# A change to a kernel

A Trainium2 kernel in Tile for eight cores. Each change is traced through the code before it is run; then its result is given, and at the end why.

## The inputs

From the reference program:

~~~python
D_MODEL = 1024
BATCH = 1
SEQ = 256
DEPTH = 2
N_ATTN = (DEPTH + 1) // 2
N_LRU = DEPTH // 2
N_DENSE = (DEPTH + 1) // 2
N_MOE = DEPTH // 2
N_HEADS = 8
HEAD_DIM = D_MODEL // N_HEADS // 2
V_DIM = 2 * HEAD_DIM
Q_BLOCK = 128
SCALE = HEAD_DIM ** -0.5
NEG_INF = -1e30
NUM_BUCKETS = 32
MAX_EXACT = NUM_BUCKETS // 2
MAX_DISTANCE = 128
D_RNN = 1280
N_LRU_BLOCKS = 10
LRU_BLOCK = D_RNN // N_LRU_BLOCKS
CONV_WIDTH = 4
LRU_C = 8.0
D_FF = 2816
N_EXPERTS = 8
TOP_K = 2
D_FF_EXPERT = 3584
NORM_EPS = 1e-6
SUBLN_EPS = 1e-5
kernel_name = "hybrid_diffattn_rglru_moe"
~~~

The reference program's inputs, by name, type and shape, before any split over the cores:

~~~text
x: bfloat16 [1, 256, 1024]
norm_mix: bfloat16 [2, 1024]
norm_ffn: bfloat16 [2, 1024]
norm_final: bfloat16 [1024]
rel_bias: bfloat16 [32, 8]
attn_w_qkv: bfloat16 [1, 1024, 3072]
attn_w_o: bfloat16 [1, 1024, 1024]
attn_lambda_q1: bfloat16 [1, 64]
attn_lambda_k1: bfloat16 [1, 64]
attn_lambda_q2: bfloat16 [1, 64]
attn_lambda_k2: bfloat16 [1, 64]
attn_subln: bfloat16 [1, 128]
lru_w_in: bfloat16 [1, 1024, 2560]
lru_conv_w: bfloat16 [1, 4, 1280]
lru_conv_b: bfloat16 [1, 1280]
lru_gate_a_w: bfloat16 [1, 10, 128, 128]
lru_gate_a_b: bfloat16 [1, 1280]
lru_gate_x_w: bfloat16 [1, 10, 128, 128]
lru_gate_x_b: bfloat16 [1, 1280]
lru_lambda: bfloat16 [1, 1280]
lru_w_out: bfloat16 [1, 1280, 1024]
ffn_w_gate: bfloat16 [1, 1024, 2816]
ffn_w_up: bfloat16 [1, 1024, 2816]
ffn_w_down: bfloat16 [1, 2816, 1024]
moe_router: bfloat16 [1, 1024, 8]
moe_w_gate: bfloat16 [1, 8, 1024, 3584]
moe_w_up: bfloat16 [1, 8, 1024, 3584]
moe_w_down: bfloat16 [1, 8, 3584, 1024]
~~~

## The kernel

This version passes the check below. Parts that the changes do not touch are left out, as marked.

~~~python
import math
import ml_dtypes
import numpy as np
import concourse.bass as bass
from concourse import mybir
f32 = mybir.dt.float32
f16 = mybir.dt.float16
bf = mybir.dt.bfloat16
i32 = mybir.dt.int32
u32 = mybir.dt.uint32
AF = mybir.ActivationFunctionType
ALU = mybir.AluOpType
AX = mybir.AxisListType
ET = mybir.EngineType
ALL = [list(range(8))]
DEPTH = 3
W8 = ("core_a", "core_b", "hbm")
PAIR = ("core_a", "core_b")
AG = "R p f -> S p R f"
def input_shard_spec():
    return {
        "rel_bias": (None, W8),
        "norm_ffn": (None, W8),
        "norm_final": (W8,),
        "attn_w_o": (None, None, W8),
        "ffn_w_gate": (None, None, W8),
        "ffn_w_up": (None, None, W8),
        "ffn_w_down": (None, W8, None),
        "lru_w_out": (None, None, W8),
        "moe_router": (None, W8, None),
        "moe_w_gate": (None, None, None, PAIR),
        "moe_w_up": (None, None, None, PAIR),
        "moe_w_down": (None, None, PAIR, None),
    }
def _bucket_onehot():
    m = np.arange(384)
    n = 255 - m
    nn = np.maximum(n, 0)
    nf = np.maximum(nn, 1).astype(np.float32)
    large = 16 + (np.log(nf / np.float32(16)) / np.float32(math.log(8.0)) * np.float32(16)).astype(np.int32)
    large = np.minimum(large, 31)
    b = np.where(n < 0, 32, np.where(nn < 16, nn, large))
    oh = np.zeros((33, 384), ml_dtypes.bfloat16)
    oh[b, m] = 1.0
    return oh
def _gather(tc, pairs):
    with tc.collective(replica_groups=ALL, shared_outs=[e for e, _ in pairs], sems=len(pairs)) as cc:
        sems = cc.sems
        incs = [cc.remote_dma_broadcast_einops(e, m, remote_sem=s, repeat=AG) for (e, m), s in zip(pairs, sems)]
        for (e, _), s, i in zip(pairs, sems, incs):
            cc.wait_inc(s, i, acquire=[e])
def _alltoall(tc, pairs):
    with tc.collective(replica_groups=ALL, shared_outs=[e for e, _ in pairs], sems=len(pairs)) as cc:
        sems = cc.sems
        incs = [cc.remote_dma_broadcast_einops(e, m, remote_sem=s, rearrange="R p S f -> S p R f") for (e, m), s in zip(pairs, sems)]
        for (e, _), s, i in zip(pairs, sems, incs):
            cc.wait_inc(s, i, acquire=[e])
def kernel(tc, ins, outs, tap=None):
    with tc.manual_schedule(engines={ET.PE, ET.Activation, ET.DVE, ET.SP, ET.Pool}):
        _body(tc, ins, outs, tap)
def _body(tc, ins, outs, tap):
    nc = tc.nc
    S, V, A, T, G = nc.sync, nc.vector, nc.scalar, nc.tensor, nc.gpsimd
    out = outs[0]
    def stt(o, i0, sc, i1, op0, op1, **k):
        return V.scalar_tensor_tensor(out=o, in0=i0, scalar=sc, in1=i1, op0=op0, op1=op1, **k)
    def dump(pool, ap, n):
        ob = pool.tile([128, n], bf, name="ob")
        V.tensor_copy(ob[:], ap)
        S.dma_start(out=out[0:128, 0:n], in_=ob[:])
    NT = [4 if l % 2 == 0 else 3 for l in range(8)]
    wgm, wum, wdm = {}, {}, {}
    DEP = mybir.DependencyInfo(mybir.DependencyClass.Sync, mybir.DependencyReason.DATA)
    issued = []
    def bulk(o, i, gate=None):
        d = S.dma_start(out=o, in_=i)
        if gate is not None:
            tc.add_manual_dep(d.ins, gate.ins.name, DEP, reason="behind an exchange")
        if len(issued) >= DEPTH:
            tc.add_manual_dep(d.ins, issued[-DEPTH].ins.name, DEP, reason="shallow queue")
        issued.append(d)
    pending = []
    def pump(n, gate=None):
        for j in range(min(n, len(pending))):
            bulk(*pending.pop(0), gate=gate if j < DEPTH else None)
    def load_expert(pool, l):
        e = par_s + l if l % 2 == 0 else l - par_s
        st = par_s * 3 if l % 2 == 0 else par_s * 4
        n = NT[l] * 128
        g = 0 if l == 7 else l
        wgm[l] = pool.tile([128, 8, n], bf, name="wgm%d" % l, tag="wgm%d" % g)
        wum[l] = pool.tile([128, 8, n], bf, name="wum%d" % l, tag="wum%d" % g)
        wdm[l] = pool.tile([128, NT[l], 1024], bf, name="wdm%d" % l, tag="wdm%d" % g)
        for w, nm in ((wgm, "moe_w_gate"), (wum, "moe_w_up")):
            src = ins[nm][0, bass.ds(e, 1), :, bass.ds(st * 128, n)].rearrange("e (k p) f -> p (e k) f", p=128)
            for q in range(2):
                pending.append((w[l][:, 4 * q:4 * q + 4, :], src[:, 4 * q:4 * q + 4, :]))
        src = ins["moe_w_down"][0, bass.ds(e, 1), bass.ds(st * 128, n), :].rearrange("e (k p) f -> p (e k) f", p=128)
        for q in range(0, NT[l], 2):
            w = min(2, NT[l] - q)
            pending.append((wdm[l][:, q:q + w, :], src[:, q:q + w, :]))
    with tc.sbuf_pool(name="keep", bufs=1) as keep, tc.psum_pool(name="jp", bufs=1) as jp:
        wz = keep.tile([128, 512], bf, name="wz")
        V.memset(wz[:], 0.0)
        jk = jp.tile([128, 512], f32, name="jk")
        def warm(n):
            for _ in range(n):
                T.matmul(jk[:], lhsT=wz[:, 0:128], rhs=wz[:], start=True, stop=True)
        NEARLY = 5
        with tc.sbuf_pool(name="pre", bufs=1) as pre:
            idf = keep.tile([128, 128], f32, name="idf")
            G.memset(idf[:], 1.0)
            G.affine_select(out=idf[:], in_=idf[:], pattern=[[-1, 128]], compare_op=ALU.is_equal, fill=0.0, base=0, channel_multiplier=1)
            rbv = pre.tile([33, 1], bf, name="rbv")
            V.memset(rbv[32:33, :], -1e30)
            onef = keep.tile([128, 128], f32, name="onef")
            V.memset(onef[:], 1.0)
            oneb = keep.tile([128, 128], bf, name="oneb")
            V.memset(oneb[:], 1.0)
            n05 = keep.tile([128, 2], f32, name="n05")
            V.memset(n05[:], -0.5)
            idb = keep.tile([128, 128], bf, name="idb")
            V.tensor_copy(idb[:], idf[:])
            idh = keep.tile([128, 128], f16, name="idh")
            V.tensor_copy(idh[:], idf[:])
            io = keep.tile([128, 512], f16, name="io")
            G.iota(io[:], pattern=[[1, 512]], base=0, channel_multiplier=0, allow_small_or_imprecise_dtypes=True)
            iof = keep.tile([128, 8], f32, name="iof")
            G.iota(iof[:], pattern=[[1, 8]], base=0, channel_multiplier=0, allow_small_or_imprecise_dtypes=True)
            tri = keep.tile([128, 128], bf, name="tri")
            G.memset(tri[:], 1.0)
            G.affine_select(out=tri[:], in_=tri[:], pattern=[[1, 128]], compare_op=ALU.is_gt, fill=0.0, base=0, channel_multiplier=-1)
            ohd = nc.inline_tensor(_bucket_onehot())
            oh = pre.tile([33, 384], bf, name="oh")
            x_sb = keep.tile([128, 2, 1024], bf, name="x_sb", tag="x3all")
            rows0 = pre.tile([8, 128], bf, name="rows0")
# ... lines 137 to 147 left out
            wqkv = pre.tile([128, 8, 3, 128], bf, name="wqkv")
# ... lines 149 to 151 left out
            rows = pre.tile([20, 128], bf, name="rows")
            lam4 = pre.tile([1, 4, 64], bf, name="lam4")
# ... lines 154 to 158 left out
            cols0 = pre.tile([128, 8], f32, name="cols0")
            cols = keep.tile([128, 20], f32, name="cols")
            x1T = pre.tile([128, 256], f32, name="x1T")
            x2T = pre.tile([128, 256], f32, name="x2T")
            oT_all = pre.tile([128, 8, 256], f16, name="oT_all", tag="xa")
            xall_f = pre.tile([128, 8, 256], f16, name="xall_f", tag="xb")
            sall_f = pre.tile([128, 8, 2], f32, name="sall_f")
            sall_l = pre.tile([128, 8, 2], f32, name="sall_l")
            dgc = pre.tile([128, 2, 4, 128], f16, name="dgc")
            xpad = pre.tile([128, 2, 260], f16, name="xpad")
            norm_at = {}
            def finish_norm(pool, sall, tag):
                s2 = pool.tile([128, 2], f32, name="s2_" + tag)
                norm_at[tag] = V.tensor_reduce(out=s2[:], in_=sall.rearrange("p r h -> p h r"), axis=AX.X, op=ALU.add)
                V.tensor_scalar(out=s2[:], in0=s2[:], scalar1=1.0 / 1024, scalar2=1e-6, op0=ALU.mult, op1=ALU.add)
                r = pool.tile([128, 2], f32, name="r_" + tag)
                G.tensor_tensor(out=r[:], in0=s2[:], in1=n05[:], op=ALU.pow)
                return r
            def spread(pool, ps, r, tag):
                d = pool.tile([128, 2, 128], f32, name="d_" + tag)
                for h in range(2):
                    V.tensor_scalar_mul(d[:, h, :], idf[:], r[:, h:h + 1])
                for h in range(2):
                    T.matmul(ps[:, h * 128:(h + 1) * 128], lhsT=onef[:], rhs=d[:, h, :], start=True, stop=True)
            tl = keep.tile([128, 2], f32, name="tl")
            def preload(func):
                A.activation(tl[:, 0:1], onef[:, 0:1], func)
            def sumsq(pool, ps, xT, tag):
                sq = pool.tile([128, 256], bf, name="sq_" + tag)
                A.activation(sq[:], xT, AF.Square)
                for h in range(2):
                    T.matmul(ps[:, h:h + 1], lhsT=sq[:, h * 128:h * 128 + 128], rhs=oneb[:, 0:1], start=True, stop=True)
                st = pool.tile([128, 2], f32, name="st_" + tag)
                norm_at["st_" + tag] = V.tensor_copy(st[:], ps[:, 0:2])
                return st
            with tc.psum_pool(name="ps0", bufs=1) as ps0, tc.sbuf_pool(name="at", bufs=1) as at:
                warm(5)
                gp = ps0.tile([1, 384], f32, name="gp", tag="m")
                T.matmul(gp[:], lhsT=rbv[:], rhs=oh[:], start=True, stop=True)
                gb = at.tile([1, 384], bf, name="gb")
                V.tensor_copy(gb[:], gp[:])
                bias = at.tile([128, 384], bf, name="bias")
# ... lines 201 to 204 left out
                par_t = keep.tile([128, 1], f32, name="par_t")
                par = par_t[:]
                wo = pre.tile([128, 8, 128], bf, name="wo")
                bulk(wo[:], ins["attn_w_o"][0].rearrange("(k p) f -> p k f", p=128))
                wgu = [keep.tile([128, 8, 384], bf, name="wgu%d" % j, tag=("wgm5", "wum5")[j]) for j in range(2)]
# ... lines 210 to 212 left out
                wd = keep.tile([128, 3, 1024], bf, name="wd", tag="wdm5")
                bulk(wd[:, 0:2, :], ins["ffn_w_down"][0, 0:256, :].rearrange("(t p) f -> p t f", p=128))
                bulk(wd[0:96, 2, :], ins["ffn_w_down"][0, 256:352, :])
                win = pre.tile([128, 8, 4, 128], bf, name="win")
# ... lines 217 to 219 left out
                gxw = pre.tile([128, 2, 2, 128], bf, name="gxw")
                bulk(gxw[:, :, 0, :], ins["lru_gate_a_w"][0, bass.ds(blk0, 2)].rearrange("b p f -> p b f"))
                bulk(gxw[:, :, 1, :], ins["lru_gate_x_w"][0, bass.ds(blk0, 2)].rearrange("b p f -> p b f"))
                wout = pre.tile([128, 10, 128], bf, name="wout")
                bulk(wout[:], ins["lru_w_out"][0].rearrange("(k p) f -> p k f", p=128))
                gf1 = keep.tile([128, 128], bf, name="gf1")
                S.dma_start(out=gf1[:], in_=ins["norm_ffn"][1:2, :].to_broadcast([128, 128]))
                gfo = keep.tile([128, 128], bf, name="gfo")
                S.dma_start(out=gfo[:], in_=ins["norm_final"][:].unsqueeze(0).to_broadcast([128, 128]))
                S.dma_start(out=par, in_=pti[bass.ds(par_s, 1), :].to_broadcast([128, 1]))
                rt = pre.tile([128, 8], bf, name="rt")
# ... lines 231 to 233 left out
                ss = at.tile([128, 2], f32, name="ss")
                junk = at.tile([128, 2, 1024], bf, name="junk")
                pc = ps0.tile([128, 8], bf, name="pc", tag="m")
# ... lines 237 to 240 left out
                xT_ps = [ps0.tile([128, 4, 256], bf, name="xT_ps%d" % i) for i in range(2)]
                xgT = at.tile([128, 8, 256], f16, name="xgT")
# ... lines 243 to 246 left out
                t0 = at.tile([128, 2], f32, name="t0")
                V.tensor_scalar(out=t0[:], in0=ss[:], scalar1=1.0 / 1024, scalar2=1e-6, op0=ALU.mult, op1=ALU.add)
                r0 = at.tile([128, 2], f32, name="r0")
# ... lines 250 to 259 left out
                q_ps = [ps0.tile([128, 256], f32, name="q_ps%d" % t) for t in range(2)]
                qT = at.tile([128, 2, 256], f16, name="qT")
                for k in range(8):
                    T.matmul(q_ps[0][:], lhsT=wqkv[:, k, 0, :], rhs=xgT[:, k, :], start=k == 0, stop=k == 7)
                rB = ps0.tile([128, 256], f32, name="rB", tag="xT_ps0")
                spread(at, rB, r0, "a")
                lp = at.tile([1, 2, 64], f32, name="lp")
                V.tensor_tensor(out=lp[:], in0=lam4[:, 0::2, :], in1=lam4[:, 1::2, :], op=ALU.mult)
                ls = at.tile([1, 2], f32, name="ls")
                V.tensor_reduce(out=ls[:], in_=lp[:], axis=AX.X, op=ALU.add)
                le = at.tile([1, 2], f32, name="le")
                A.activation(le[:], ls[:], AF.Exp)
                rBs = at.tile([128, 256], f32, name="rBs")
# ... lines 273 to 277 left out
                v_ps = ps0.tile([128, 2, 128], f32, name="v_ps", tag="xT_ps1")
                v = at.tile([128, 2, 128], f16, name="v")
                for k in range(8):
                    T.matmul(v_ps[:, 0, :], lhsT=xgT[:, k, 0:128], rhs=wqkv[:, k, 2, :], start=k == 0, stop=k == 7)
                RNG = [(0, 128), (128, 384)]
                sc = ps0.tile([128, 2, 512], f32, name="sc")
# ... lines 284 to 290 left out
                nl = at.tile([1, 1], f32, name="nl")
                stt(nl[:], le[:, 1:2], -0.2, le[:, 0:1], ALU.add, ALU.subtract)
                nl_ps = ps0.tile([128, 1], f32, name="nl_ps", tag="m")
                T.matmul(nl_ps[:], lhsT=onef[0:1, :], rhs=nl[:], start=True, stop=True)
                nlb = at.tile([128, 1], f32, name="nlb")
                for k in range(8):
                    T.matmul(v_ps[:, 1, :], lhsT=xgT[:, k, 128:256], rhs=wqkv[:, k, 2, :], start=k == 0, stop=k == 7)
                mx = [at.tile([128, 2], f32, name="mx%d" % i) for i in range(2)]
                sm = [at.tile([128, 2], f32, name="sm%d" % i) for i in range(2)]
                p_sb = [at.tile([128, 2, hi - lo], f16, name="p_sb%d" % lo) for lo, hi in RNG]
                oT = at.tile([128, 256], f16, name="oT")
# ... lines 302 to 309 left out
                pc1 = ps0.tile([128, 20], bf, name="pc1", tag="m")
# ... lines 311 to 313 left out
                BL = [[0], [0, 1]]
                a_sb = [at.tile([128, 128 * (1 + q)], f16, name="a_sb%d" % q) for q in range(2)]
                aT = [at.tile([128, 1 + q, 128], f16, name="aT%d" % q) for q in range(2)]
                on = [at.tile([128, 128], f16, name="on%d" % q) for q in range(2)]
                oj = [at.tile([128, 128], f32, name="oj%d" % q) for q in range(2)]
                tmp = [{nm: at.tile([128, 1], f32, name="t_%s%d" % (nm, q)) for nm in ("rs", "cf", "e0", "so", "to", "ro")} for q in range(2)]
                warm(2)
                def mix(q):
                    s0, t_ = sm[q][:, 0:1], tmp[q]
                    V.reciprocal(t_["rs"][:], sm[q][:, 1:2])
                    stt(t_["cf"][:], s0, nlb[:], t_["rs"][:], ALU.mult, ALU.mult)
                    stt(a_sb[q][:], p_sb[q][:, 1, :], t_["cf"][:], p_sb[q][:, 0, :], ALU.mult, ALU.add)
                    stt(t_["e0"][:], s0, 1e-5 / 0.64, s0, ALU.mult, ALU.mult)
                    for b_ in BL[q]:
                        T.transpose(aT_ps[q][:, b_, :], a_sb[q][:, b_ * 128:b_ * 128 + 128], idh[:])
                def weigh(q):
                    V.tensor_copy(aT[q][:], aT_ps[q][:])
                    for b_ in BL[q]:
                        T.matmul(o_ps[q][:], lhsT=aT[q][:, b_, :], rhs=v[:, b_, :], start=b_ == 0, stop=b_ == q)
                    A.activation(oj[q][:], o_ps[q][:], AF.Square, accum_out=tmp[q]["so"][:])
                def root(q):
                    stt(tmp[q]["to"][:], tmp[q]["so"][:], 1.0 / 128 / 0.64, tmp[q]["e0"][:], ALU.mult, ALU.add)
                    G.tensor_tensor(out=tmp[q]["ro"][:], in0=tmp[q]["to"][:], in1=n05[:, 0:1], op=ALU.pow)
                def scaled(q):
                    V.tensor_scalar_mul(on[q][:], o_ps[q][:], tmp[q]["ro"][:])
                    T.transpose(oT_ps[q][:], on[q][:], idh[:])
                def put(q):
                    return V.tensor_scalar_mul(oT[:, q * 128:q * 128 + 128], oT_ps[q][:], cols[:, 3:4])
                V.tensor_copy(cols[:], pc1[:])
                aT_ps = [ps0.tile([128, 1 + q, 128], f16, name="aT_ps%d" % q, tag=("q_ps0", "m")[q]) for q in range(2)]
                o_ps = [ps0.tile([128, 128], f32, name="o_ps%d" % q, tag=("q_ps1", "xT_ps1")[q]) for q in range(2)]
                mix(0)
                weigh(0)
                oT_ps = [ps0.tile([128, 128], f16, name="oT_ps%d" % q, tag=("xT_ps0", "q_ps0")[q]) for q in range(2)]
                mix(1)
                root(0)
                weigh(1)
                warm(3)
                scaled(0)
                root(1)
                put(0)
                warm(2)
                scaled(1)
                oT_at = put(1)
                _gather(tc, [(oT_all[:], oT[:])])
                pump(1, oT_at)
                xo_ps = ps0.tile([128, 256], bf, name="xo_ps", tag="m")
                for h in range(2):
                    T.transpose(xo_ps[:, h * 128:(h + 1) * 128], x_sb[:, h, bass.ds(own, 128)], idb[:])
                warm(10)
                xoT = at.tile([128, 256], f32, name="xoT")
                V.tensor_copy(xoT[:], xo_ps[:])
                xoTg = at.tile([128, 256], f32, name="xoTg")
                V.tensor_scalar_mul(xoTg[:], xoT[:], cols[:, 1:2])
                spl = pre.tile([128, 2], f32, name="spl")
                t2 = pre.tile([128, 2], f32, name="t2")
# ... lines 370 to 377 left out
                hb = pre.tile([128, 4], f32, name="hb")
                V.tensor_scalar_mul(hb[:], cols[:, 4:8], 0.5)
                rtg = pre.tile([128, 16], f32, name="rtg")
                x1_ps = ps0.tile([128, 256], f32, name="x1_ps", tag="xT_ps0")
                for k in range(8):
                    T.matmul(x1_ps[:], lhsT=wo[:, k, :], rhs=oT_all[:, k, :], start=k == 0, stop=k == 7)
                xg1 = pre.tile([128, 256], f16, name="xg1")
# ... lines 385 to 388 left out
                sp_ps = ps0.tile([128, 2], f32, name="sp_ps", tag="m")
                st1 = sumsq(pre, sp_ps, x1T[:], "f")
                pump(8, norm_at["st_f"])
                preload(AF.Silu)
                _gather(tc, [(xall_f[:], xg1[:]), (sall_f[:], st1[:])])
                warm(10)
                V.tensor_tensor(out=spl[:], in0=spl[:], in1=t2[:], op=ALU.add)
                sp4 = pre.tile([128, 2], f32, name="sp4")
                nsp4 = pre.tile([128, 2], f32, name="nsp4")
                V.tensor_scalar_mul(sp4[:], spl[:], 4.0)
                V.tensor_scalar_mul(nsp4[:], spl[:], -4.0)
                x1Tg = pre.tile([128, 256], f32, name="x1Tg")
                V.tensor_scalar_mul(x1Tg[:], x1T[:], cols[:, 0:1])
            with tc.psum_pool(name="ps1", bufs=1, reuse_waits="tile") as ps1, tc.sbuf_pool(name="ff", bufs=1, reuse_waits="tile") as ff:
                rf = ps1.tile([128, 256], f32, name="rf")
                rfs = ff.tile([128, 256], f32, name="rfs")
                dn = [ps1.tile([128, 2, 256], f32, name="dn%d" % i) for i in range(4)]
                aT_f = ff.tile([128, 3, 256], f16, name="aT_f")
                dT = ff.tile([128, 8, 256], f16, name="dT")
                HW = [128, 128, 96]
                gu_f = {}
                def up_f(t):
                    w = HW[t]
                    if t == 2:
                        gu_f[t] = [ps1.tile([128, 256], f32, name="gu_f2%d" % j, tag=("rf", "gu_f0")[j])[:] for j in range(2)]
                    else:
                        gu = ps1.tile([128, 2, 256], f32, name="gu_f%d" % t, tag="gu_f%d" % t)
                        gu_f[t] = [gu[:, j, :] for j in range(2)]
                    for j in range(2):
                        for k in range(8):
                            T.matmul(gu_f[t][j][0:w], lhsT=wgu[j][:, k, t * 128:t * 128 + w], rhs=xall_f[:, k, :], start=k == 0, stop=k == 7)
                def act_f(t):
                    w = HW[t]
                    tg, tu, sg = [ff.tile([128, 256], f32, name="%s%d" % (nm, t)) for nm in ("tg", "tu", "sgf")]
                    V.tensor_tensor(out=tg[0:w], in0=gu_f[t][0][0:w], in1=rfs[0:w], op=ALU.mult)
                    A.activation(sg[0:w], tg[0:w], AF.Silu)
                    V.tensor_tensor(out=tu[0:w], in0=gu_f[t][1][0:w], in1=rfs[0:w], op=ALU.mult)
                    V.tensor_tensor(out=aT_f[0:w, t, :], in0=tu[0:w], in1=sg[0:w], op=ALU.mult)
                def down_f(t):
                    w = HW[t]
                    for k in range(8):
                        T.matmul(dn[k // 2][:, k % 2, :], lhsT=wd[0:w, t, k * 128:k * 128 + 128], rhs=aT_f[0:w, t, :], start=t == 0 and k % 2 == 0, stop=t == 2 and k % 2 == 1)
                r1 = finish_norm(ff, sall_f[:], "f")
                up_f(0)
# ... lines 433 to 442 left out
                for i in range(4):
                    dT_at = (A.copy if i % 2 else V.tensor_copy)(dT[:, 2 * i:2 * i + 2, :], dn[i][:])
                dall = pre.tile([128, 8, 256], f16, name="dall", tag="xc")
                _alltoall(tc, [(dall[:], dT[:])])
                pump(2, dT_at)
                warm(13)
                V.tensor_scalar_mul(rtg[:, 0:8], rt[:], cols[:, 2:3])
                for j in range(2):
                    V.tensor_copy(rtg[:, 8 + j:16:2], rtg[:, 1 - j:8:2])
                x2_ps = ps1.tile([128, 256], f32, name="x2_ps", tag="gu_f0")
                for k in range(8):
                    T.matmul(x2_ps[:], lhsT=idh[:], rhs=dall[:, k, :], start=k == 0, stop=k == 7)
                xg2 = pre.tile([128, 256], f16, name="xg2")
                stt(xg2[:], x2_ps[:], cols[:, 0:1], x1Tg[:], ALU.mult, ALU.add)
                V.tensor_tensor(out=x2T[:], in0=x2_ps[:], in1=x1T[:], op=ALU.add)
                if tap == "x2T":
                    return dump(ff, x2T[:], 256)
                sp2_ps = ps1.tile([128, 2], f32, name="sp2_ps", tag="gu_f1")
                st2 = sumsq(pre, sp2_ps, x2T[:], "l")
                pump(10, norm_at["st_l"])
                preload(AF.Exp)
                xall_l = pre.tile([128, 8, 256], f16, name="xall_l", tag="xa")
                _gather(tc, [(xall_l[:], xg2[:]), (sall_l[:], st2[:])])
                x2o_ps = ps1.tile([128, 2, 128], f32, name="x2o_ps", tag="rf")
                for h in range(2):
                    T.transpose(x2o_ps[:, h, :], x2T[:, h * 128:h * 128 + 128], idf[:])
                x2o = keep.tile([128, 2, 128], f32, name="x2o")
                V.tensor_copy(x2o[:], x2o_ps[:])
                warm(9)
            with tc.psum_pool(name="ps2", bufs=1, reuse_waits="tile") as ps2, tc.sbuf_pool(name="lr", bufs=1, reuse_waits="tile") as lr:
                def t22(nm, dt=f32):
                    return lr.tile([128, 2, 256], dt, name=nm)
                y, xc = t22("y", f16), t22("xc", f16)
                ta, ti, av, a2, tz, hs, gg, g2 = [t22(n) for n in ("ta", "ti", "av", "a2", "tz", "hs", "gg", "g2")]
                yall = [pre.tile([128, 8, 256], f16, name="yall%d" % b, tag=("xb", "xc")[b]) for b in range(2)]
                rb = ps2.tile([128, 256], f32, name="rb")
                rbs = lr.tile([128, 256], f32, name="rbs")
                xb_ps = [ps2.tile([128, 256], f32, name="xb_ps%d" % i) for i in range(2)]
                gt_ps = [ps2.tile([128, 256], f32, name="gt_ps%d" % i) for i in range(2)]
                cv_ps = [ps2.tile([128, 256], f32, name="cv_ps%d" % i) for i in range(2)]
                r2 = finish_norm(lr, sall_l[:], "l")
                load_expert(keep, 5)
                def proj(ps, j, ks):
                    for k in ks:
                        T.matmul(ps[:], lhsT=win[:, k, j, :], rhs=xall_l[:, k, :], start=k == 0, stop=k == 7)
                def pad(b_):
                    V.tensor_tensor(out=xpad[:, b_, 3:259], in0=xb_ps[b_][:], in1=rbs[:], op=ALU.mult)
                def conv(b_):
                    for j in range(4):
                        T.matmul(cv_ps[b_][:], lhsT=dgc[:, b_, j, :], rhs=xpad[:, b_, j:j + 256], start=j == 0, stop=j == 3)
                    A.activation(xc[:, b_, :], cv_ps[b_][:], AF.Identity, bias=cols[:, 10 + b_:11 + b_])
                gx_ps = [[None, None], [None, None]]
                def gates(b_):
                    for j in range(2):
                        gx_ps[b_][j] = ps2.tile([128, 256], f32, name="gx%d%d" % (b_, j), tag="%s_ps%d" % (("xb", "cv")[j], b_))
                        T.matmul(gx_ps[b_][j][:], lhsT=gxw[:, b_, j, :], rhs=xc[:, b_, :], start=True, stop=True)
# ... lines 499 to 506 left out
                def rec(b_):
                    A.activation(ta[:, b_, :], gx_ps[b_][0][:], AF.Tanh, scale=0.5, bias=hb[:, b_:b_ + 1])
                    A.activation(av[:, b_, :], ta[:, b_, :], AF.Exp, scale=nsp4[:, b_:b_ + 1], bias=nsp4[:, b_:b_ + 1])
# ... lines 510 to 522 left out
                def a_part(b_):
                    V.tensor_tensor(out=a2[:, b_, :], in0=av[:, b_, :], in1=av[:, b_, :], op=ALU.mult)
                    stt(tz[:, b_, :], a2[:, b_, :], 1.0, tz[:, b_, :], ALU.add, ALU.mult)
                def g_part(b_):
                    V.tensor_tensor(out=gg[:, b_, :], in0=gt_ps[b_][:], in1=rbs[:], op=ALU.mult)
                    V.tensor_tensor(out=g2[:, b_, :], in0=gg[:, b_, :], in1=gg[:, b_, :], op=ALU.mult)
                    stt(g2[:, b_, :], g2[:, b_, :], 1.0 / 0.044715, gg[:, b_, :], ALU.add, ALU.mult)
                    A.activation(g2[:, b_, :], g2[:, b_, :], AF.Tanh, scale=0.044715 * math.sqrt(2.0 / math.pi))
# ... lines 531 to 544 left out
                    y_at = stt(y[:, b_, :], hs[:, b_, :], 0.5, gg[:, b_, :], ALU.mult, ALU.mult)
                if tap == "y":
                    return dump(lr, y[:].rearrange("p a f -> p (a f)"), 512)
                _gather(tc, [(yall[b_][:], y[:, b_, :]) for b_ in range(2)])
                pump(3, y_at)
                warm(26)
                x3T_ps = ps2.tile([128, 256], f32, name="x3T_ps", tag="xb_ps0")
                x3_ps = ps2.tile([128, 2, 128], f32, name="x3_ps", tag="cv_ps0")
                for b_ in range(2):
                    for R in range(5):
                        T.matmul(x3T_ps[:], lhsT=wout[:, 2 * R + b_, :], rhs=yall[b_][:, R, :], start=b_ + R == 0, stop=b_ == 1 and R == 4)
                    for h in range(2):
                        for R in range(5):
                            T.matmul(x3_ps[:, h, :], lhsT=yall[b_][:, R, h * 128:h * 128 + 128], rhs=wout[:, 2 * R + b_, :],
                                     start=b_ + h + R == 0, stop=b_ + h == 2 and R == 4)
                x3T = lr.tile([128, 256], f32, name="x3T")
                V.tensor_tensor(out=x3T[:], in0=x3T_ps[:], in1=x2T[:], op=ALU.add)
                sq3 = lr.tile([128, 256], bf, name="sq3")
                A.activation(sq3[:], x3T[:], AF.Square)
                preload(AF.Silu)
                lg_ps = ps2.tile([128, 2, 17], f32, name="lg_ps", tag="xb_ps1")
# ... lines 566 to 569 left out
                st3 = lr.tile([128, 34], f32, name="st3")
                V.tensor_copy(st3[:], lg_ps[:].rearrange("p a f -> p (a f)"))
                x3o = keep.tile([128, 2, 128], f32, name="x3o")
                V.tensor_tensor(out=x3o[:], in0=x3_ps[:], in1=x2o[:], op=ALU.add)
                if tap == "x3":
                    return dump(lr, x3o[:].rearrange("p a f -> p (a f)"), 256)
                x3g = keep.tile([128, 256], f16, name="x3g")
                x3g_at = V.tensor_tensor(out=x3g[:].rearrange("p (a f) -> p a f", a=2), in0=x3o[:], in1=gf1[:].unsqueeze(1).to_broadcast([128, 2, 128]), op=ALU.mult)
                x3all = keep.tile([128, 8, 256], f16, name="x3all", tag="x3all")
                st3all = keep.tile([128, 8, 34], f32, name="st3all")
                _gather(tc, [(st3all[:], st3[:]), (x3all[:], x3g[:])])
                warm(8)
        with tc.sbuf_pool(name="mo", bufs=1, reuse_waits="tile") as mo, tc.psum_pool(name="ps3", bufs=1, reuse_waits="tile") as ps3:
            sgs = [mo.tile([128, 256], bf, name="sg%d" % i) for i in range(2)]
            ybs = [mo.tile([128, 8, 256], f16, name="yb%d" % i) for i in range(2)]
            gus = [ps3.tile([128, 2, 256], f32, name="gu%d" % i) for i in range(3)]
            for z in sgs + gus:
                V.memset(z[:], 0.0)
            load_expert(mo, 6)
            load_expert(keep, 7)
            pump(99, x3g_at)
            sv = st3all[:].rearrange("p r (a f) -> p a f r", a=2)
            lg = mo.tile([128, 2, 8], f32, name="lg")
            V.tensor_reduce(out=lg[:], in_=sv[:, :, bass.ds(par_s * 8, 8), :], axis=AX.X, op=ALU.add)
            rr = mo.tile([128, 2], f32, name="rr")
# ... lines 595 to 599 left out
            m8 = mo.tile([128, 2, 8], f32, name="m8")
            i8 = mo.tile([128, 2, 8], u32, name="i8")
            oh2 = mo.tile([128, 2, 2, 8], f32, name="oh2")
            M = mo.tile([128, 2, 8], bf, name="M")
# ... lines 604 to 607 left out
            i8f = mo.tile([128, 2, 2], f32, name="i8f")
# ... lines 609 to 612 left out
            pos_ps = ps3.tile([128, 3, 8], f32, name="pos_ps", tag="dp0")
# ... lines 614 to 617 left out
            T.matmul(pos_ps[:, 2, :], lhsT=oneb[:], rhs=M[:, 1, :], start=False, stop=True)
            warm(4)
            rM = mo.tile([128, 2, 8], f32, name="rM")
            V.tensor_tensor(out=rM[:], in0=M[:], in1=rr[:].unsqueeze(2).to_broadcast([128, 2, 8]), op=ALU.mult)
            pos = mo.tile([128, 3, 8], f32, name="pos")
            V.tensor_copy(pos[:], pos_ps[:])
            cnt = pos[:, 2, :]
            regi = mo.tile([1, 16], i32, name="regi")
            V.tensor_scalar_max(regi[:, 0:8], cnt[0:1], 1.0)
            P = [mo.tile([128, 2, 256], bf, name="P%d" % l, tag="P%d" % (l % 2)) for l in range(8)]
            def build_p(l):
                for h in range(2):
                    V.tensor_scalar(out=P[l][:, h, :], in0=io[:, 0:256], scalar1=pos[:, h, l:l + 1], scalar2=rM[:, h, l:l + 1], op0=ALU.is_equal, op1=ALU.mult)
                    yield
            for _ in build_p(0):
                pass
            pairc = mo.tile([128, 4], f32, name="pairc")
            base = mo.tile([128, 4], f32, name="base")
# ... lines 636 to 639 left out
            off = mo.tile([128, 2, 8], f32, name="off")
# ... lines 641 to 644 left out
            V.tensor_copy(regi[:, 8:16], off[0:1, 0, :])
            for _ in build_p(1):
                pass
            Y = mo.tile([128, 8, 768], f16, name="Y")
            xg = [mo.tile([128, 8, 256], bf, name="xgm%d" % l, tag="xgm%d" % (l % 2)) for l in range(8)]
            ac = [mo.tile([128, 4, 256], bf, name="ac%d" % l, tag="ac%d" % (l % 2)) for l in range(8)]
            sT = [T.shape_register(i) for i in range(4)]
            sA = [A.shape_register(i) for i in range(6)]
            def load(eng, i, lo, hi):
                return nc.s_assert_within(eng.value_load(regi[0:1, i:i + 1]), lo, hi, skip_runtime_bounds_check_because="counts of 256 tokens, at least 1, and their sums below 512")
            def set_t(l):
                n = load(T, l, 1, 256)
                T.move_shape([sT[l % 4]], [[(1, n)]])
            def set_a(l):
                n = load(A, l, 1, 256)
                A.move_shape([sA[l % 3]], [[(1, n)]])
                A.move_shape([sA[3 + l % 3]], [[(1, n), (256, 2)]])
            def gather(l, kp):
                s = sT[l % 4]
                gp = ps3.tile([128, 2, 256], f32, name="gp%d_%d" % (l, kp), tag=("ga0", "ga1", "dp0", "dp1")[kp if l == 0 else kp % 2])
                for j in range(2):
                    k = 2 * kp + j
                    for h in range(2):
                        T.matmul(gp[:, j, :].shape_from_register(s), lhsT=x3all[:, k, h * 128:h * 128 + 128],
                                 rhs=P[l][:, h, :].shape_from_register(s), start=h == 0, stop=h == 1)
                sa = sA[3 + l % 3]
                A.activation(xg[l][:, 2 * kp:2 * kp + 2, :].shape_from_register(sa), gp[:].shape_from_register(sa), AF.Copy)
            ctr = [0]
            def up(l, t):
                s = sT[l % 4]
                gu = gus[ctr[0] % 3]
                sg_ = sgs[ctr[0] % 2]
                ctr[0] += 1
                for j, w in enumerate((wgm[l], wum[l])):
                    for k in range(8):
                        T.matmul(gu[:, j, :].shape_from_register(s), lhsT=w[:, k, t * 128:t * 128 + 128],
                                 rhs=xg[l][:, k, :].shape_from_register(s), start=k == 0, stop=k == 7)
                A.activation(sg_[:].shape_from_register(sA[l % 3]), gu[:, 0, :].shape_from_register(sA[l % 3]), AF.Silu)
                V.tensor_tensor(out=ac[l][:, t, :], in0=sg_[:], in1=gu[:, 1, :], op=ALU.mult)
            def down(l, kps):
                s = sT[l % 4]
                yb = ybs[l % 2]
                for kp in kps:
                    dp = ps3.tile([128, 2, 256], f32, name="dp%d_%d" % (l, kp), tag="dp%d" % (kp % 2))
                    for j in range(2):
                        k = 2 * kp + j
                        for t in range(NT[l]):
                            T.matmul(dp[:, j, :].shape_from_register(s), lhsT=wdm[l][:, t, k * 128:k * 128 + 128],
                                     rhs=ac[l][:, t, :].shape_from_register(s), start=t == 0, stop=t == NT[l] - 1)
                    sa = sA[3 + l % 3]
                    A.activation(yb[:, 2 * kp:2 * kp + 2, :].shape_from_register(sa), dp[:].shape_from_register(sa), AF.Copy)
                if 3 not in kps:
                    return
                if l < 6:
                    G.tensor_copy(Y[:, :, bass.ds(load(G, 8 + l, 0, 512), 256)], yb[:])
                else:
                    V.tensor_copy(Y[:, :, bass.ds(vo6[0], 256)], yb[:])
            vo6, vo7 = [], []
            def down_last():
                l, s = 7, sT[7 % 4]
                for kp in range(4):
                    dp = gus[(ctr[0] + kp) % 3]
                    for j in range(2):
                        k = 2 * kp + j
                        for t in range(NT[l]):
                            T.matmul(dp[:, j, :].shape_from_register(s), lhsT=wdm[l][:, t, k * 128:k * 128 + 128],
                                     rhs=ac[l][:, t, :].shape_from_register(s), start=t == 0, stop=t == NT[l] - 1)
                    if kp % 2:
                        A.activation(Y[:, 2 * kp:2 * kp + 2, bass.ds(vo7[1], 256)], dp[:], AF.Copy)
                    else:
                        V.tensor_copy(Y[:, 2 * kp:2 * kp + 2, bass.ds(vo7[0], 256)], dp[:])
            gt = mo.tile([128, 2, 2], f32, name="gt")
            sl = mo.tile([128, 2, 2, 2], f32, name="sl")
            def slots():
                dv = mo.tile([128, 2], f32, name="dv")
                V.tensor_tensor(out=dv[:], in0=m8[:, :, 0], in1=m8[:, :, 1], op=ALU.subtract)
                yield
                V.tensor_tensor(out=dv[:], in0=dv[:], in1=rr[:], op=ALU.mult)
                yield
                A.activation(dv[:], dv[:], AF.Tanh, scale=0.5)
                yield
                V.tensor_scalar(out=gt[:, :, 0], in0=dv[:], scalar1=0.5, scalar2=0.5, op0=ALU.mult, op1=ALU.add)
                yield
                V.tensor_scalar(out=gt[:, :, 1], in0=dv[:], scalar1=-0.5, scalar2=0.5, op0=ALU.mult, op1=ALU.add)
                yield
                slo = mo.tile([128, 2, 2, 2], f32, name="slo")
                for o in range(2):
                    slot = mo.tile([128, 2, 8], f32, name="slot%d" % o)
                    ohs = mo.tile([128, 2, 2, 8], f32, name="ohs%d" % o)
                    V.tensor_tensor(out=slot[:], in0=pos[:, 0:2, :], in1=off[:, o, :].unsqueeze(1).to_broadcast([128, 2, 8]), op=ALU.add)
                    yield
                    V.tensor_tensor(out=ohs[:], in0=oh2[:], in1=slot[:].unsqueeze(2).to_broadcast([128, 2, 2, 8]), op=ALU.mult)
                    yield
                    V.tensor_reduce(out=slo[:, o], in_=ohs[:], axis=AX.X, op=ALU.add)
                    yield
                sd = mo.tile([128, 2, 2], f32, name="sd")
                V.tensor_tensor(out=sd[:], in0=slo[:, 1], in1=slo[:, 0], op=ALU.subtract)
                yield
                stt(sl[:, 0], sd[:], par, slo[:, 0], ALU.mult, ALU.add)
                yield
                stt(sd[:], sd[:], par, slo[:, 1], ALU.mult, ALU.subtract)
                yield
                V.tensor_scalar_mul(sl[:, 1], sd[:], -1.0)
                yield
            Gma = keep.tile([128, 2, 4, 256], f16, name="Gma")
            pgas = [keep.tile([128, 2, 512], f16, name="pga%d" % o, tag=("wum1", "wdm1")[o]) for o in range(2)]
            def combine_matrix(o):
                pga = pgas[o]
                for h in range(2):
                    pg2 = mo.tile([128, 512], f16, name="pg2%d%d" % (o, h), tag="pg2")
                    V.tensor_scalar(out=pga[:, h, :], in0=io[:], scalar1=sl[:, o, h, 0:1], scalar2=gt[:, h, 0:1], op0=ALU.is_equal, op1=ALU.mult)
                    yield
                    V.tensor_scalar(out=pg2[:], in0=io[:], scalar1=sl[:, o, h, 1:2], scalar2=gt[:, h, 1:2], op0=ALU.is_equal, op1=ALU.mult)
                    yield
                    V.tensor_tensor(out=pga[:, h, :], in0=pga[:, h, :], in1=pg2[:], op=ALU.add)
                    yield
            def combine_transposed(o):
                pga = pgas[o]
                Gp = ps3.tile([128, 4, 256], f16, name="Gp%d" % o, tag="dp%d" % o)
                for q in range(4):
                    for h in range(2):
                        T.transpose(Gp[:, q, h * 128:h * 128 + 128], pga[:, h, q * 128:q * 128 + 128], idh[:])
                for q in range(4):
                    (A.copy if q % 2 else V.tensor_copy)(Gma[:, o, q], Gp[:, q])
            def all_background():
                for l in range(2, 6):
                    yield from build_p(l)
                for i, _ in enumerate(slots()):
                    if i < 3 or i % 3 == 2:
                        yield
                yield from build_p(6)
                yield from build_p(7)
                for o in range(2):
                    yield from combine_matrix(o)
            background = all_background()
            def step(n):
                for _ in range(n):
                    next(background, None)
            set_t(0)
            set_a(0)
            for kp in range(4):
                gather(0, kp)
            set_t(1)
            set_t(2)
            set_a(1)
            for l in range(8):
                more = l < 7
                up(l, 0)
                step(more)
                if more:
                    gather(l + 1, 0)
                if l == 7:
                    vo6.append(load(V, 14, 0, 512))
                    vo7.append(load(V, 15, 0, 512))
                    vo7.append(load(A, 15, 0, 512))
                if l:
                    down(l - 1, [0] if more else [0, 1])
                up(l, 1)
                step(more)
                if l:
                    down(l - 1, [1, 2] if more else [2, 3])
                if more:
                    gather(l + 1, 1)
                if NT[l] == 4:
                    up(l, 2)
                    step(1)
                if more:
                    gather(l + 1, 2)
                    if l:
                        down(l - 1, [3])
                    gather(l + 1, 3)
                if l < 5:
                    set_t(l + 3)
                up(l, NT[l] - 1)
                step(more)
                if l < 6:
                    set_a(l + 2)
            down_last()
            yr = [keep.tile([128, 8, 256], f16, name="yr%d" % i, tag=("wgm2", "wum2")[i]) for i in range(2)]
            _alltoall(tc, [(yr[i][:], Y[:, :, i * 256:i * 256 + 256]) for i in range(2)])
            step(99)
            combine_transposed(0)
            combine_transposed(1)
            warm(4)
            Yt = keep.tile([128, 2, 4, 128], f16, name="Yt", tag="wgm3")
            x4o = mo.tile([128, 2, 128], f32, name="x4o")
            pay = mo.tile([128, 2, 128], bf, name="pay")
            payf = mo.tile([128, 2], f32, name="payf")
            sj = mo.tile([128, 2, 128], f32, name="sj")
            xp = [ps3.tile([128, 128], f32, name="xp%d" % h, tag="gu%d" % h) for h in range(2)]
            def turn(i, o):
                yp = ps3.tile([128, 2, 128], f32, name="yp%d%d" % (i, o), tag=("ga0", "ga1", "dp0", "dp1")[2 * i + o])
                for q in range(2):
                    for k in range(4):
                        T.matmul(yp[:, q, :], lhsT=yr[i][:, 2 * k + o, q * 128:q * 128 + 128], rhs=idh[:], start=k == 0, stop=k == 3)
                (A.copy if o else V.tensor_copy)(Yt[:, o, 2 * i:2 * i + 2, :], yp[:])
            def merge(i, os):
                for h in range(2):
                    for o in os:
                        for q in (2 * i, 2 * i + 1):
                            T.matmul(xp[h][:], lhsT=Gma[:, o, q, h * 128:h * 128 + 128], rhs=Yt[:, o, q, :], start=o + q == 0, stop=o == 1 and q == 3)
            turn(0, 0)
            turn(0, 1)
# ... lines 848 to 859 left out
            pfall = mo.tile([128, 8, 2], f32, name="pfall")
            pall = keep.tile([128, 8, 256], bf, name="pall", tag="wdm2")
            _gather(tc, [(pfall[:], payf[:]), (pall[:], pay[:].rearrange("p a f -> p (a f)"))])
            pv = pall[:].rearrange("p r (a f) -> p a r f", a=2)
            fs = mo.tile([128, 2], f32, name="fs")
            V.tensor_reduce(out=fs[:], in_=pfall[:].rearrange("p r a -> p a r"), axis=AX.X, op=ALU.add)
            V.tensor_scalar(out=fs[:], in0=fs[:], scalar1=1.0 / 1024, scalar2=1e-6, op0=ALU.mult, op1=ALU.add)
            fr = mo.tile([128, 2], f32, name="fr")
            G.tensor_tensor(out=fr[:], in0=fs[:], in1=n05[:], op=ALU.pow)
            ob = keep.tile([128, 2, 1024], bf, name="ob", tag="wgm1")
# ... lines 870 to 873 left out
~~~

## The check

Each version is built for the chip and then run in the instruction-level simulator with its race detector on. The run must end, and the outputs must be finite and agree with the reference within bounds. A version can fail by a data race, a semaphore race, a deadlock, NaN or inf, wrong values, a read of memory that it has not written, or a refusal by the build. The simulator fills memory that was never written with NaN and refuses most reads of bytes that still belong to an earlier tile. Tile gives a tile its slot at its first write; tiles of one tag take their slots in the order in which the code first writes them, while other ready work may be reordered; a deadlock over slots is found when the kernel is built.

## Change 1, to the kernel above

~~~diff
--- before.py
+++ after.py
@@ -49,6 +49,22 @@
         incs = [cc.remote_dma_broadcast_einops(e, m, remote_sem=s, repeat=AG) for (e, m), s in zip(pairs, sems)]
         for (e, _), s, i in zip(pairs, sems, incs):
             cc.wait_inc(s, i, acquire=[e])
+class _Exchanges:
+    def __init__(self, tc, outs):
+        self.cm = tc.collective(replica_groups=ALL, shared_outs=outs, sems=len(outs))
+        self.cc = self.cm.__enter__()
+        self.sems = list(self.cc.sems)
+    def send(self, pairs, **pattern):
+        now = [(e, m, self.sems.pop(0)) for e, m in pairs]
+        incs = [self.cc.remote_dma_broadcast_einops(e, m, remote_sem=s, **pattern) for e, m, s in now]
+        for (e, _, s), i in zip(now, incs):
+            self.cc.wait_inc(s, i, acquire=[e])
+    def gather(self, pairs):
+        self.send(pairs, repeat=AG)
+    def alltoall(self, pairs):
+        self.send(pairs, rearrange="R p S f -> S p R f")
+    def close(self):
+        self.cm.__exit__(None, None, None)
 def _alltoall(tc, pairs):
     with tc.collective(replica_groups=ALL, shared_outs=[e for e, _ in pairs], sems=len(pairs)) as cc:
         sems = cc.sems
@@ -443,7 +459,9 @@
                 for i in range(4):
                     dT_at = (A.copy if i % 2 else V.tensor_copy)(dT[:, 2 * i:2 * i + 2, :], dn[i][:])
                 dall = pre.tile([128, 8, 256], f16, name="dall", tag="xc")
-                _alltoall(tc, [(dall[:], dT[:])])
+                xall_l = pre.tile([128, 8, 256], f16, name="xall_l", tag="xa")
+                ex = _Exchanges(tc, [dall[:], xall_l[:], sall_l[:]])
+                ex.alltoall([(dall[:], dT[:])])
                 pump(2, dT_at)
                 warm(13)
                 V.tensor_scalar_mul(rtg[:, 0:8], rt[:], cols[:, 2:3])
@@ -461,8 +479,8 @@
                 st2 = sumsq(pre, sp2_ps, x2T[:], "l")
                 pump(10, norm_at["st_l"])
                 preload(AF.Exp)
-                xall_l = pre.tile([128, 8, 256], f16, name="xall_l", tag="xa")
-                _gather(tc, [(xall_l[:], xg2[:]), (sall_l[:], st2[:])])
+                ex.gather([(xall_l[:], xg2[:]), (sall_l[:], st2[:])])
+                ex.close()
                 x2o_ps = ps1.tile([128, 2, 128], f32, name="x2o_ps", tag="rf")
                 for h in range(2):
                     T.transpose(x2o_ps[:, h, :], x2T[:, h * 128:h * 128 + 128], idf[:])
@@ -545,7 +563,10 @@
                     y_at = stt(y[:, b_, :], hs[:, b_, :], 0.5, gg[:, b_, :], ALU.mult, ALU.mult)
                 if tap == "y":
                     return dump(lr, y[:].rearrange("p a f -> p (a f)"), 512)
-                _gather(tc, [(yall[b_][:], y[:, b_, :]) for b_ in range(2)])
+                x3all = keep.tile([128, 8, 256], f16, name="x3all", tag="x3all")
+                st3all = keep.tile([128, 8, 34], f32, name="st3all")
+                ex = _Exchanges(tc, [yall[0][:], yall[1][:], st3all[:], x3all[:]])
+                ex.gather([(yall[b_][:], y[:, b_, :]) for b_ in range(2)])
                 pump(3, y_at)
                 warm(26)
                 x3T_ps = ps2.tile([128, 256], f32, name="x3T_ps", tag="xb_ps0")
@@ -575,15 +596,16 @@
                     return dump(lr, x3o[:].rearrange("p a f -> p (a f)"), 256)
                 x3g = keep.tile([128, 256], f16, name="x3g")
                 x3g_at = V.tensor_tensor(out=x3g[:].rearrange("p (a f) -> p a f", a=2), in0=x3o[:], in1=gf1[:].unsqueeze(1).to_broadcast([128, 2, 128]), op=ALU.mult)
-                x3all = keep.tile([128, 8, 256], f16, name="x3all", tag="x3all")
-                st3all = keep.tile([128, 8, 34], f32, name="st3all")
-                _gather(tc, [(st3all[:], st3[:]), (x3all[:], x3g[:])])
+                ex.gather([(st3all[:], st3[:]), (x3all[:], x3g[:])])
+                ex.close()
                 warm(8)
         with tc.sbuf_pool(name="mo", bufs=1, reuse_waits="tile") as mo, tc.psum_pool(name="ps3", bufs=1, reuse_waits="tile") as ps3:
             sgs = [mo.tile([128, 256], bf, name="sg%d" % i) for i in range(2)]
             ybs = [mo.tile([128, 8, 256], f16, name="yb%d" % i) for i in range(2)]
             gus = [ps3.tile([128, 2, 256], f32, name="gu%d" % i) for i in range(3)]
-            for z in sgs + gus:
+            for z in gus:
+                A.copy(z[:], wz[:].rearrange("p (a f) -> p a f", a=2))
+            for z in sgs:
                 V.memset(z[:], 0.0)
             load_expert(mo, 6)
             load_expert(keep, 7)
@@ -702,13 +724,18 @@
             vo6, vo7 = [], []
             def down_last():
                 l, s = 7, sT[7 % 4]
-                for kp in range(4):
-                    dp = gus[(ctr[0] + kp) % 3]
+                dps = [gus[(ctr[0] + kp) % 3] for kp in range(4)]
+                def part(kp, ts):
                     for j in range(2):
                         k = 2 * kp + j
-                        for t in range(NT[l]):
-                            T.matmul(dp[:, j, :].shape_from_register(s), lhsT=wdm[l][:, t, k * 128:k * 128 + 128],
-                                     rhs=ac[l][:, t, :].shape_from_register(s), start=t == 0, stop=t == NT[l] - 1)
+                        for t in ts:
+                            T.matmul(dps[kp][:, j, :].shape_from_register(s), lhsT=wdm[l][:, t, k * 128:k * 128 + 128],
+                                     rhs=ac[l][:, t, :].shape_from_register(s), start=j + t == 0, stop=j == 1 and t == NT[l] - 1)
+                for kp in range(2):
+                    part(kp, range(NT[l] - 1))
+                for kp in range(4):
+                    part(kp, range(NT[l] - 1 if kp < 2 else 0, NT[l]))
+                    dp = dps[kp]
                     if kp % 2:
                         A.activation(Y[:, 2 * kp:2 * kp + 2, bass.ds(vo7[1], 256)], dp[:], AF.Copy)
                     else:
@@ -790,7 +817,7 @@
             for l in range(8):
                 more = l < 7
                 up(l, 0)
-                step(more)
+                step(1)
                 if more:
                     gather(l + 1, 0)
                 if l == 7:
@@ -800,14 +827,14 @@
                 if l:
                     down(l - 1, [0] if more else [0, 1])
                 up(l, 1)
-                step(more)
+                step(1)
                 if l:
                     down(l - 1, [1, 2] if more else [2, 3])
                 if more:
                     gather(l + 1, 1)
                 if NT[l] == 4:
                     up(l, 2)
-                    step(1)
+                    step(2)
                 if more:
                     gather(l + 1, 2)
                     if l:
@@ -823,9 +850,11 @@
             yr = [keep.tile([128, 8, 256], f16, name="yr%d" % i, tag=("wgm2", "wum2")[i]) for i in range(2)]
             _alltoall(tc, [(yr[i][:], Y[:, :, i * 256:i * 256 + 256]) for i in range(2)])
             step(99)
+            warm(3)
             combine_transposed(0)
+            warm(6)
             combine_transposed(1)
-            warm(4)
+            warm(7)
             Yt = keep.tile([128, 2, 4, 128], f16, name="Yt", tag="wgm3")
             x4o = mo.tile([128, 2, 128], f32, name="x4o")
             pay = mo.tile([128, 2, 128], bf, name="pay")
~~~

### Trace

**Step 1, the hunks in order.**
- `_Exchanges` opens one `tc.collective` by hand, pops one semaphore per sent pair, and closes later.
- The first use joins `dall` (tag `xc`), `xall_l` (tag `xa`) and `sall_l`: three semaphores, one collective.
- The second joins `yall[0]`, `yall[1]`, `st3all` and `x3all` (tag `x3all`): four semaphores.
- `gus` (three PSUM banks) are zeroed by `A.copy` from `wz`; `sgs` keep `V.memset`.
- `down_last` splits the sums over t into partial groups, with start at j=0, t=0 only.
- In the expert loop, `step(more)` becomes `step(1)` after `up(l, 0)` and `up(l, 1)`, and `step(1)` becomes `step(2)` after `up(l, 2)`. This moves writes of `P[l]` (tags `P0`, `P1`).
- `warm` calls are added around `combine_transposed`, all on bank `jk`.

**Step 2, first exchange.** Could `xall_l` be opened to remote writes while its old tenant is in use? The tenant of `xa` is `oT_all`. Its last printed read is `T.matmul(x1_ps[:], lhsT=wo[:, k, :], rhs=oT_all[:, k, :]...`, far earlier and feeding `x1T`. `sall_l` has its own tag. `dall`'s semaphore is the first popped and each semaphore carries one pair, so no wait can be met by another pair's increment. `wait_inc(..., acquire=[e])` precedes the `x2_ps` reads.

**Step 3, second exchange.** The old tenant of tag `x3all` is `x_sb`, last read in print by the `xo_ps` transposes. `yall[1]` takes `xc` after `dall`, which the `x2_ps` matmuls have read. `st3` and `x3g` are written before the second `ex.gather`. All four outputs are named at opening and each gets its own semaphore. The ordinary work between opening and `close()` depends on the builder, whose rule for that is not printed; no fault can be pointed at here.

**Step 4, zeroing `gus`.** The source is `wz` [128,512] bf16, viewed as [128,2,256]; the destination is fp32 PSUM with the same shape. The Trainium skill's PSUM page allows ScalarE writes of 4-byte dtypes. `wz` was set by `V.memset` and never changes.

**Step 5, `down_last`.** There are four even l with 4 `up` calls and four odd l with 3, so `ctr` ends at 28. `dps` is `gus[1], gus[2], gus[0], gus[1]`. Part 0 runs j=0, t=0 (start), t=1, then j=1, t=0,1 without start. Does j=1 add onto stale data? The PSUM page says the start clears the bits of the whole 2 KiB bank on the written quadrants, and columns 256 onward are not written by j=0, so their first write overwrites. The later t=2 adds in both halves. Part 1 lies in another bank, so it clears nothing here. `dps[3]` restarts `gus[1]` only after the copy of `dps[0]` in code order. The sums come out right.

**Step 6, numbering the background items.** Each `next` runs one item. P2 is 1–2, P3 is 3–4, P4 is 5–6, P5 is 7–8. `slots()` yields at i=0,1,2,5,8,11,14, giving 9–15. P6 is 16–17, P7 is 18–19. The tag is `"P%d" % (l % 2)` with one buffer, so P4 waits for all reads of P2, and P5 for all reads of P3. `gather(l+1, ...)` is in iteration l: P2's reads are in iteration 1, P3's in iteration 2.

**Step 7, iteration 0 by hand.** The items are 1 after `up(0,0)`, 2 after `up(0,1)`, 3 and 4 after `up(0,2)`, and 5 after `up(0,3)`. Item 3 (P3 half 0) waits for `gather(1,3)`; the Tensor queue then needs only banks `ga0`/`ga1`, freed by ScalarE copies already ahead of it, so it gets there. Item 5 (P4 half 0) waits for `gather(2,3)` in iteration 1. Before that come `up(1,0)`, `down(0,...)` and `up(1,1)`. `ac[0][:, 3]` is written by the multiply of `up(0,3)`, ahead of item 5, and gus[1], gus[2] were read by multiplies ctr 1 and 2. Early, but it completes.

**Step 8, iteration 1.** NT[1]=3. Item 6 follows `up(1,0)`; item 7 follows `up(1,1)`; item 8 follows `up(1,2)`. Item 7 is P5 half 0, the first write of P5, needing the slot of P3. Can P3 be released? Its last read is `gather(3,3)` in iteration 2. The Vector order is: multiply of `up(1,1)`, item 7, multiply of `up(1,2)`. The last is `V.tensor_tensor(out=ac[l][:, t, :]...` for ac[1], t=2.

The Tensor order in iteration 2 is `up(2,0)`, `gather(3,0)`, `down(1,[0])`, `up(2,1)`, `down(1,[1,2])`, `gather(3,1)`, `up(2,2)`, `gather(3,2)`, `down(1,[3])`, `gather(3,3)`. `down(1,[0])` reads `ac[l][:, t, :]` for t in `range(NT[l])`, so t=2 as well. It waits for the multiply of `up(1,2)`, which stands behind item 7, which waits for `gather(3,3)`, which stands behind `down(1,[0])`. The cycle is closed.

**Step 9, was the same cycle there before?** Before, iteration 0 ran 1+1+1+1=4 items, and iteration 1 ran 5, 6 and then 7 after `up(1,2)`. Item 7 came after the t=2 multiply, so `down(1,[0])` could run. In iteration 2 the silu of ctr 9 would wait for sgs[1], read by multiply ctr 7 behind item 7, but `gather(3,2)` and `gather(3,3)` need only ga0 and ga1, freed by copies queued before that silu. So the earlier counts escaped and the new ones do not.

**Step 10, could reordering break the cycle?** The body runs under `tc.manual_schedule(engines={ET.PE, ET.Activation, ET.DVE, ET.SP, ET.Pool})`, which names both engines concerned, so their order reads as the code's order. If ready work could still pass item 7, the multiply would escape. That is the remaining doubt.

**Step 11, the rest.** The extra `warm` matmuls write only `jk`. The `step(1)` calls at l=7 draw combine items or nothing; `step(99)` still drains the rest.

**Step 12, weighing.** The exchanges, the zeroing and the split sums close. The moved first write of P5 forms a cycle between the Vector and Tensor queues that does not depend on timing. The forecast is a deadlock over the `P1` slot, found when the kernel is built.

Verdict before the run: it deadlocks (chance of passing: 14 in 100).

### Result

The version deadlocked.

~~~text
concourse.bass_interp.DeadlockException: Deadlock detected!
Tile P5_1029 (needed by I-1305, InstTensorScalarPtr from kernel.py::652) is waiting for a slot of tag 'P1' of pool 'mo' (bufs=1); all of that tag's slots are held by P3_1027.
If the tiles on a line above must be live at the same time, raise bufs= for their tag or give some of them another tag.
Core 0, ins I-1379, InstTensorTensor from kernel.py::705 deadlocked waiting for instruction I-1305, InstTensorScalarPtr from kernel.py::652 to start in instruction I-1379
Core 0, ins I-1380, InstTensorScalarPtr from kernel.py::652 deadlocked waiting for instruction I-1379, InstTensorTensor from kernel.py::705 to start in instruction I-1380
Core 0, ins I-1410, InstTensorTensor from kernel.py::705 deadlocked waiting for instruction I-1380, InstTensorScalarPtr from kernel.py::652 to start in instruction I-1410
Core 0, ins I-1412, InstTensorTensor from kernel.py::747 deadlocked waiting for instruction I-1410, InstTensorTensor from kernel.py::705 to start in instruction I-1412
Core 0, ins I-1422, InstMatmult from kernel.py::714 deadlocked waiting for instruction I-1379, InstTensorTensor from kernel.py::705 to complete in instruction I-1422
Core 0, ins I-1423, InstMatmult from kernel.py::714 deadlocked waiting for instruction I-1422, InstMatmult from kernel.py::714 to start in instruction I-1423
Core 0, ins I-1424, InstMatmult from kernel.py::714 deadlocked waiting for instruction I-1422, InstMatmult from kernel.py::714 to start in instruction I-1424
Core 0, ins I-1425, InstMatmult from kernel.py::714 deadlocked waiting for instruction I-1379, InstTensorTensor from kernel.py::705 to complete in instruction I-1425
Core 0, ins I-1425, InstMatmult from kernel.py::714 deadlocked 
~~~

## Trying a fix

Step 8 found this cycle: I-1305 is item 7, the first write of P5, held by P3; I-1379 is the multiply of `up(1, 2)`; I-1422 is `down(1, [0])`. `step(2)` in iteration 0 pulled item 7 forward. One item fewer there suffices.

~~~diff
--- before.py
+++ after.py
@@ -835,5 +835,5 @@
                 if NT[l] == 4:
                     up(l, 2)
-                    step(2)
+                    step(2 if l else 1)
                 if more:
                     gather(l + 1, 2)
~~~

Iterations 0 and 1 now end at items 4 and 7, so item 7 follows the multiply of `up(1, 2)`. Iterations 2 to 4 end at 12, 15 and 20. Item 16 follows `gather(4, 3)`; item 18 stands after `up(4, 2)`, and nothing before `gather(5, 3)` needs a later Vector write. The remaining risk is a race in the two long-open exchanges, which the deadlock may have hidden. A pass is likely. Chance of passing: 85 in 100.

The patched version passed the check.

The pass confirms that one item fewer in iteration 0 cures the deadlock, and it exposed no race in the exchanges; the patched version was not run on a chip. `step(2)` stays for l = 2, 4 and 6, so only the extra item of iteration 0 is given up. Another place would be iteration 1: its item after `up(1, 1)` could be issued after `up(1, 2)` instead. The run tested no hunk of the change alone.

## Why change 1 failed

The deciding rule is Tile's: with one buffer, a new tile's first write waits until the old tile's last reader is done, and, under the manual schedule used here, it holds back everything behind it on its engine's queue. The message names the tag and the holder; the closing edge through `gather(3, 3)` comes from the code. Before the change, four items in iteration 0 put item 7 behind the t=2 multiply, which protected these lines.

On a chip. The build stops while the instructions are being ordered, so no program exists and nothing reaches a chip.

The trace in hindsight. The forecast was right. Steps 8 and 9 decided it, and both hold. The message settles step 10's doubt: the t=2 multiply did not pass item 7. Step 3's doubt about work between opening and `close()` is settled for the simulator, since the patched version leaves the exchanges untouched and passed. Steps 2 and 3 name last reads only "in print" or from printed lines, because lines between are left out.

To carry over. When a change moves the first write of a tile, for example by altering how many background items are issued per iteration or where, renumber the items and check that each first write to a one-buffer tag comes after the old tile's last read, or that neither that write nor anything queued behind it on its engine is needed ahead of that read.
